# A change to a kernel

A Trainium2 kernel in Tile. Each change is traced through the code before it is run; then its result is given, and at the end why.

## The inputs

From the reference program:

~~~python
D_MODEL = 1024
BATCH = 1
SEQ = 512
DEPTH = 1
DEC_BATCH = 8
DEC_SEQ = 8
PAST_LEN = 4096
PAGE_SIZE = 128
P_DIM = 256
H_A = 4
DH_A = 64
E_A = 2 * DH_A
H_R = 4
K_R = 128
V_R = 128
HGRN_CHUNK = 32
Q_BLOCK = 128
N_GROUPS = 4
EXPERTS_PER_GROUP = 4
N_EXPERTS = N_GROUPS * EXPERTS_PER_GROUP
TOP_K = 2
D_EXPERT = 256
ROPE_THETA = 10000.0
EPS = 1e-6
NEG_INF = -1e30
ATT_WIDTH = H_A * E_A
REC_WIDTH = H_R * V_R
IN_WIDTHS = (2 * H_A * DH_A, 2 * H_A * DH_A, H_A * E_A, H_R * K_R, H_R * K_R, H_R * V_R, H_R * V_R, D_MODEL, D_MODEL)
D_IN = sum(IN_WIDTHS)
kernel_name = 'diffattn_hgrn2_hmoe_hybrid_step'
~~~

The reference program's inputs, by name, type and shape:

~~~text
x_prompt: float32 [1, 512, 1024]
x_sample: float32 [8, 8, 1024]
p_prompt: float32 [1, 1, 512, 256]
p_sample: float32 [1, 8, 8, 256]
cache_k: float32 [1, 320, 128, 4, 2, 64]
cache_v: float32 [1, 320, 128, 4, 128]
state_hgrn: float32 [1, 8, 4, 128, 128]
page_table: int32 [8, 32]
g_mix: float32 [1, 1024]
w_in: float32 [1, 1024, 5632]
lam: float32 [1, 4, 64]
g_subln: float32 [1, 128]
lb_param: float32 [2, 512]
g_rec: float32 [1, 128]
w_branch_a: float32 [1, 512, 1024]
w_branch_r: float32 [1, 512, 1024]
w_out: float32 [1, 1024, 1024]
g_ffn: float32 [1, 1024]
w_route_group: float32 [1, 1024, 4]
b_route_group: float32 [1, 4]
w_route_expert: float32 [1, 1024, 16]
b_route_expert: float32 [1, 16]
w_exp_gate: float32 [1, 16, 1024, 256]
w_exp_up: float32 [1, 16, 1024, 256]
w_exp_down: float32 [1, 16, 256, 1024]
g_ple: float32 [1, 1024]
w_ple_gate: float32 [1, 1024, 1024]
w_ple: float32 [1, 256, 1024]
g_final: float32 [1024]
~~~

## The kernel

This version passes the check below. Parts that the changes do not touch are left out, as marked.

~~~python
from collections import defaultdict
from contextlib import ExitStack
import numpy as np
import concourse.bass as bass
import concourse.tile as tile
from concourse import mybir
F32 = mybir.dt.float32
F32R = mybir.dt.float32r
BF = mybir.dt.bfloat16
I32 = mybir.dt.int32
AF = mybir.ActivationFunctionType
ALU = mybir.AluOpType
AX = mybir.AxisListType
PSUM = bass.MemoryType.PSUM
D = 1024
SEQ = 512
NB = 8
T = 8
# ... lines 19 to 23 left out
H = 4
# ... lines 25 to 29 left out
NE = 16
# ... lines 31 to 86 left out
NV = 5
VW = 1
KA = 4
KG = 5
# ... lines 91 to 110 stand in the diff
    base = {"q": 0, "k": 512, "v": 1024, "qr": 1536, "fr": 2048, "ir": 2560, "gr": 3072, "ga": 3584, "gg": 4608}
    order = [("q", h) for h in range(4)]
    gates = [("ga", m) for m in range(8)] + [("gg", m) for m in reversed(range(8))]
    for x in ORDER:
        if isinstance(x, int):
            order, gates = order + gates[:x], gates[x:]
        else:
            order += [("k", x[1]), ("v", x[1])] if x[0] == "kv" else [(w, x[1]) for w in ("fr", "qr", "ir", "gr")]
# ... lines 119 to 131 left out
def wkey(tl):
    return ("e", tl) if tl < NE else ("f", tl - NE)
def _horder():
    r = []
    for tl in range(NE + 2):
        k, b = wkey(tl), wkey(tl - 1)
        now = [(*k, q) for q in range(4)] if tl <= NE else []
        then = [(*b, q) for q in (4, 5)] if tl else []
        r += now[:2] + then[:1] + now[2:] + then[1:]
    return r + [("pg", k) for k in range(8)]
HORDER = _horder()
class Event:
    def __init__(self):
        self.t = None
class Lane:
    def __init__(self, gen, prio, t=0.0):
        self.gen, self.prio, self.t, self.wait, self.done, self.eng = gen, prio, t, None, Event(), None
def _free(ap):
    return int(np.prod(ap.shape[1:]))
class Engine:
    def __init__(self, k, eng, cost):
        self.k, self.eng, self.cost, self.clk, self.last = k, eng, cost, 0.0, None
    def __getattr__(self, name):
        f = getattr(self.eng, name)
        def g(*a, **kw):
            lane = self.k.lane
            if "dma" in name:
                out = kw.get("out", a[0] if a else None)
# ... lines 160 to 162 left out
            else:
                hop = 0.0 if lane.eng is None else (0.0 if self is self.k.pe else 0.06) if lane.eng is self else HOP
# ... lines 165 to 197 left out
class Kern:
    def __init__(self, tc, a, o):
# ... lines 200 to 203 left out
        nc.raw = r
# ... lines 205 to 210 left out
        self.lanes, self.lane = [], None
        self.cap, self.used, self.bufs = {}, {}, {}
        self.sure, self.held = {"qkv": 2, "attn": 5, "hgrn": 3}, 0
    def spawn(self, gen, prio):
        l = Lane(gen, prio, self.lane.t if self.lane else 0.0)
        self.lanes.append(l)
        return l.done
    def run_lanes(self, until=None):
        while self.lanes if until is None else any(e.t is None for e in until):
            ok = [l for l in self.lanes if self.can(l)]
            if not ok:
                raise RuntimeError(f"lanes stuck: {[(l.gen.__name__, l.wait) for l in self.lanes]} {self.used}")
            now = [l for l in ok if l.t <= self.pe.clk]
            if now:
                l = min(now, key=lambda x: x.prio)
            else:
                l = min(ok, key=lambda x: x.t)
                self.pe.clk = l.t
            self.lane = l
            try:
                w = next(l.gen)
                l.wait = w
            except StopIteration:
                l.done.t = l.t
                self.lanes.remove(l)
            self.lane = None
    def can(self, l):
        w = l.wait
        if w is None:
            return True
        if isinstance(w, Event):
            if w.t is None:
                return False
            l.t = max(l.t, w.t)
            l.wait = None
            return True
# ... lines 247 to 258 stand in the diff
        ev.t = self.lane.t
    def free(self, tag, n=1):
        self.used[tag] -= n
        assert self.used[tag] >= 0
    def take(self, tag):
        self.used[tag] += 1
        assert self.used[tag] <= self.cap[tag], tag
    def pool(self, st, name, tags, **kw):
        p = st.enter_context(self.tc.tile_pool(name=name, bufs=1, **kw))
        for k, v in tags.items():
            self.cap[k], self.used[k], self.bufs[k] = v, 0, v
            self.pools[k] = p
    def tl(self, tag, shape, dt=F32):
        self.n += 1
        self.take(tag)
        return self.pools[tag].tile(list(shape), dt, name=f"{tag}_{self.n}", tag=tag, bufs=self.bufs[tag])
    def f(self, dt=F32, w=NT):
        return self.tl("F", [128, w], dt)
    def t(self, pool, shape, dt=F32, tag=None):
        self.n += 1
        return pool.tile(list(shape), dt, name=f"{tag}_{self.n}", tag=tag)
    def small(self, shape, dt=F32, tag="sm"):
        self.n += 1
        w = int(np.prod(shape[1:]))
        return (self.pQ if w > 32 else self.pS).tile(list(shape), dt, name=f"{tag}_{self.n}", tag=f"{tag}{w}", bufs=8 if tag == "sm" and w <= 16 else 4 if tag == "oh" else 1 if tag in ("al", "w", "wx", "d") else 2)
    def cb(self, k):
        o, n = COFF[k]
        return (self.constc if k in CC else self.constb)[:, o:o + n]
    def aside(self, f):
        t, eng = self.lane.t, self.lane.eng
        f()
        e, self.lane.t, self.lane.eng = self.lane.t + HOP2, t, eng
        return e
    def split(self, hi, lo, src):
        self.nc.scalar.copy(hi, src)
        self.nc.vector.tensor_tensor(lo, src, hi.bitcast(F32), op=ALU.subtract)
    def rstd(self, ss, n, shape):
# ... lines 296 to 298 left out
        x, ti, y, tm = (self.pS.tile(list(shape), d, name=f"{t}_{self.n}", tag=f"{t}{w}", bufs=4)
# ... lines 300 to 306 left out
        for _ in range(3):
# ... lines 308 to 335 left out
    def setup_rest(self):
# ... lines 337 to 371 left out
        hg = self.t(self.pK, [128, 1], F32, "hgrec")
# ... lines 373 to 375 left out
    def lane_start(self):
# ... lines 377 to 379 left out
        ones = self.t(self.pK, [128, 128], F32, "ones")
        nc.raw.vector.memset(ones, 1.0)
        nc.raw.scalar.activation(self.small([128, 1]), ones[:, 0:1], AF.Exp)
        self.ones = ones
        self.xh, self.xl = [], []
        xr, ar = [], []
# ... lines 386 to 394 left out
        self.constb = self.t(self.pK, [128, ncb], F32, "constb")
# ... lines 396 to 458 left out
    def issue_w(self, j):
        i, c = j // 2, slice(j % 2 * 512, j % 2 * 512 + 512)
        raw = self.tl("raw", [128, 512])
# ... lines 462 to 475 left out
    def lane_wsplit(self):
        for i in range(60):
            yield self.wrev[2 * i]
            kind, j = CHUNKS[i]
            if kind != "out" or j not in HYS:
                yield ("hi", 1)
                yield ("lo", 1)
                hi, lo = self.tl("hi", [128, 1024], F32R), self.tl("lo", [128, 1024], F32R)
            else:
                yield self.midev
                yield ("Hy", 2)
                hi, lo = self.tl("Hy", [128, 1024], F32R), self.tl("Hy", [128, 1024], F32R)
# ... lines 488 to 494 left out
    def in_proj(self, i):
# ... lines 496 to 499 left out
        hi, lo = (x.rearrange("p (k c) -> p k c", k=8) for x in self.wsp[c])
        z, late = None, []
        gate = IN_ORDER[i][0] in ("gg", "ga")
        for n in range(2):
            yield ("in", 1)
            ps = self.tl("in", [128, 512])
# ... lines 506 to 640 left out
    def lane_attn(self):
# ... lines 642 to 648 left out
        for h in range(4):
            yield self.hev[h]
            for qb in range(4):
# ... lines 652 to 661 left out
                for c in range(2):
                    s = s2[c]
                    nc.vector.tensor_tensor(s[:, n - 128:n], s[:, n - 128:n], self.cb("causal"), op=ALU.add)
                    mx = self.small([128, 1])
# ... lines 666 to 787 left out
    def lane_values(self):
        nc = self.nc
        acc = self.tl("acc", [128, 4, 128])
# ... lines 791 to 822 left out
    def finish_batch(self, b):
        nc = self.nc
        ob = self.ob[b]
        on = self.small([128, 128])
        bm = self.small([64, 128])
        sm, sl = self.sm[b % 3], self.sl[b % 3]
        xm, xt = self.xm, self.small([128, 32])
# ... lines 830 to 890 left out
        self.at = [self.t(self.pR, [128, 128], F32, f"at{i}") for i in range(2)]
# ... lines 892 to 896 left out
    def split_y(self, b, h):
        yield ("H", 1)
        hl = self.tl("H", [128, 2, NT], F32R)
        y = self.y[b, h]
        if b:
            self.split(hl[:, 0], hl[:, 1], y)
        else:
            self.split(hl[:, 0, :SEQ], hl[:, 1, :SEQ], y[:, :SEQ])
            self.split(hl[:, 0, SEQ:], hl[:, 1, SEQ:], self.yas[:, h])
        self.free("F")
        self.ysp[b, h] = hl
        self.set(self.yev[b, h])
    def branches(self):
# ... lines 910 to 913 left out
        for b in (1, 0):
            for m in range(8):
                i = CH_AT["br", (1 - b) * 4 + m // 2]
                yield self.wev[2 * i + 1]
                hi, lo = (x.rearrange("p (m k c) -> p m k c", m=2, k=4)[:, m % 2] for x in self.wsp[i])
                yield self.gev[b, m]
                g, gr = self.gt[b, m], self.gt[1, m]
                for n in range(2):
                    tag = "in" if self.midev.t is None else ("in", "in", "sc")[bank % 3]
                    bank += 1
                    yield (tag, 1)
                    ps = self.tl(tag, [128, 512])
                    for k in range(4):
                        yield self.yev[b, k]
                        yh, yl = self.ysp[b, k][:, 0], self.ysp[b, k][:, 1]
                        nc.tensor.matmul(ps[:, :HALF], hi[:, k], yh[:, sl[n]], start=k == 0, stop=False)
                        nc.tensor.matmul(ps[:, :HALF], hi[:, k], yl[:, sl[n]], start=False, stop=False)
                        nc.tensor.matmul(ps[:, :HALF], lo[:, k], yh[:, sl[n]], start=False, stop=k == 3)
                    self.aside(lambda: nc.vector.scalar_tensor_tensor(g[:, sl[n]], g[:, sl[n]], 1.0, ps[:, :HALF], op0=ALU.add, op1=ALU.mult))
                    self.free(tag)
                if m % 2:
                    self.free("hi")
                    self.free("lo")
                if b == 0:
# ... lines 938 to 944 stand in the diff
                    self.free("F", 2)
                    self.mg.append((h, l))
                    self.mgev[m].t = e
                self.set(self.brev[8 * (1 - b) + m])
            self.free("H", 4)
    def rows_setup(self):
        nc, a = self.nc, self.a
        W = self.tt
# ... lines 953 to 962 left out
        nc.vector.tensor_copy(cbf[:, 1], self.ones)
# ... lines 964 to 972 left out
    def grow_load(self, i, tag):
        g = self.tl(tag, [128, D])
        e = self.aside(lambda: (self.nc.gpsimd if i else self.nc.sync).dma_start(g, self.a["grows"][i:i + 1, :].to_broadcast([128, D])))
        self.grow[i] = g
        return e
    def lane_route(self, i):
        nc = self.nc
        t0, n = TOK[i]
        for j in range(2):
# ... lines 982 to 985 left out
            xs = x1[:n, j * 512:j * 512 + 512]
            hT = self.f(w=512)
            self.aside(lambda: nc.scalar.activation(hT[:n], xs, AF.Square, accum_out=self.ssq[:n, i, j:j + 1]))
            yield ("F", 1)
# ... lines 990 to 996 stand in the diff
            yield ("aux", 1)
            p = self.tl("aux", (128, 4, 128))
            for k in range(4):
                nc.tensor.transpose(p[:, k, :n], xs[:, k * 128:k * 128 + 128], self.cb("ident")[:n, :n])
            nc.scalar.copy(hT.rearrange("p (k t) -> p k t", k=4)[:, :, :n], p[:, :, :n])
            self.free("aux")
            if j:
                def rstd():
                    ss = self.ssq[:n, i, 0:1]
                    nc.vector.tensor_tensor(ss, ss, self.ssq[:n, i, 1:2], op=ALU.add)
                    self.rr[i] = yield from self.rstd(ss, D, [n, 1])
                er = self.spawn(rstd(), self.lane.prio)
# ... lines 1009 to 1021 left out
        self.set(self.lgev[i])
# ... lines 1023 to 1028 left out
        if self.routed == 5:
            for c, n, i in ((0, 128, 4), (512, 64, 1)):
                nc.gpsimd.dma_start(self.hf_d[c:c + i * n, D:].rearrange("(i p) c -> p i c", i=i), self.rc[:n, c // 128:c // 128 + i])
            self.free("H")
    def lane_mdma(self):
        yield self.plev
        for i, key in enumerate(HORDER):
            if i < NMR + 2:
                yield self.wrev[min(119, MPACE[0] + int(i * MPACE[1]))]
            if key == ("f", 0, 0):
                yield self.ovev
                self.expert(0)
            if key == ("e", 8, 0):
                yield self.pwev
                yield ("H", 1)
                self.plt = self.tl("H", [128, 2, NT])
                self.hres = 0
# ... lines 1046 to 1065 stand in the diff
            self.set(self.xgev[tl])
            self.lane.t -= 1.5
    def lane_further(self, j):
        self.expert(j)
        for q in range(6):
            yield from self.mload(("f", j, q))
    def run(self):
        tc, nc = self.tc, self.nc
        EV = lambda n: [Event() for _ in range(n)]
        self.pools = {}
        self.go, self.kvgo, self.rbev, self.qev, self.newev, self.slev, self.slev2, self.ovev, self.kvend = EV(9)
        self.xev, self.wrev, self.wev, self.zev, self.kev, self.vev = EV(8), EV(120), EV(120), EV(44), EV(128), EV(128)
        self.xev1, self.hev, self.accev, self.finev, self.ptev = EV(10), EV(4), EV(NB), EV(NB), EV(4 * NB)
        self.cbev, self.midev, self.setev, self.inev, self.gatego, self.outev, self.plev, self.gapev, self.pwev, self.growev = EV(10)
# ... lines 1080 to 1086 stand in the diff
        self.gsev, self.gev, self.gt = EV(44), {(b, m): Event() for b in range(2) for m in range(8)}, {}
        self.yev, self.ysp = {(b, h): Event() for b in range(2) for h in range(4)}, {}
        self.grow, self.x1, self.routed, self.rr = {}, [], 0, {}
        self.mrev, self.mwev = defaultdict(Event), defaultdict(Event)
        self.mraw, self.mw, self.xg, self.xs, self.hid, self.pw = {}, {}, {}, {}, {}, {}
        self.xgev, self.xsev, self.hidev = EV(NTL), EV(NTL), EV(NTL)
        tiles = list(range(NE + 1))
        with ExitStack() as ctx:
            self.ctx = ctx
            ctx.enter_context(tc.manual_schedule())
            one = lambda st, name, **k: st.enter_context(tc.tile_pool(name=name, bufs=1, **k))
            self.pK, self.pS = one(ctx, "pK"), one(ctx, "pS")
            dram = one(ctx, "dr", space=bass.MemoryType.DRAM)
            self.hf_d = dram.tile([NT, D + 2], F32, name="hf_d")
            self.g_d = dram.tile([44, 128, NT], F32, name="g_d")
            self.y_d = dram.tile([NTL * 128, D], F32, name="y_d")
            self.pool(ctx, "pH", {"H": 8}, side="right")
            self.c1 = ExitStack()
            self.pool(ctx, "psA", {"in": 2, "sc": 2, "acc": 1, "aux": 3}, space=PSUM)
            self.ca, ck = ExitStack(), ExitStack()
            self.pJ = one(self.ca, "pJ")
            self.pool(self.ca, "pA", {**CAPS, "raw": 3, "hi": 2, "lo": 2})
            self.pR, self.pQ = one(ck, "pR"), one(ck, "pQ")
            self.pool(ck, "pKV", {"K": NK, "V": NV, "P": 1, "pt": 2, "ob": 2, "raw2": 3, "S": 5})
            mid, gap, alls = [self.inev], [], []
            lanes = [(self.lane_start(), 0), (self.lane_wdma(), 0), (self.lane_kv(), 0), (self.lane_setup(), 0),
# ... lines 1113 to 1117 left out
            for k, (g, w) in enumerate(lanes):
                e = self.spawn(g, k)
                alls.append(e)
                if w:
                    (None, mid, gap)[w].append(e)
# ... lines 1123 to 1136 stand in the diff
    def lane_pv(self):
        nc = self.nc
        for h in range(4):
            ss = self.small([128, 4], F32, "pss")
            for qb in range(4):
# ... lines 1142 to 1153 left out
                self.used["p0"] -= 1
                nc.scalar.copy(pts[:, :n], pt[:, :qb + 1].rearrange("p k t -> p (k t)"))
# ... lines 1156 to 1161 left out
                def end():
                    scr = self.small([128, 128])
                    nc.scalar.copy(y[:, qb * 128:qb * 128 + 128], po)
# ... lines 1165 to 1174 left out
            r = yield from self.rstd(ss, E, [128, 4])
# ... lines 1176 to 1350 left out
    def lane_dispatch(self):
        nc, W = self.nc, self.tt
        V = nc.vector
        for e in self.lgev:
# ... lines 1355 to 1358 left out
        def argmax(v, oh, tag):
            m, eq, ix = W(tag, 5), W("eq", 5, 4), W("ix", 5)
            V.reduce_max(m, v, axis=AX.X)
            V.tensor_tensor(eq, v, bc(m[:, :, None], 5, 4), op=ALU.is_ge)
            V.scalar_tensor_tensor(eq, eq, -64.0, bc(self.io64[:, None, :], 5, 4), op0=ALU.mult, op1=ALU.add)
            V.tensor_reduce(ix, eq, axis=AX.X, op=ALU.min)
# ... lines 1365 to 1371 left out
        V.reduce_sum(ls, tmp, axis=AX.X)
# ... lines 1373 to 1384 left out
        V.tensor_tensor(mb, oh[:, 0], oh[:, 1], op=ALU.add)
        yield
        yield ("aux", 2)
        pr = self.tl("aux", (128, 5, 16))
# ... lines 1389 to 1394 stand in the diff
        V.reduce_sum(r, R.rearrange("p c i e -> p (c i) e"), axis=AX.X)
        yield
        s4, q, rr, q0 = W("s4", 10, 4), W("q", 10), W("rr", 10), W("q0", 10)
        V.tensor_tensor(s4, bc(self.thr[:, None, :], 10, 4), bc(r[:, :, None], 10, 4), op=ALU.is_le)
        V.reduce_sum(q, s4, axis=AX.X)
# ... lines 1400 to 1414 left out
        self.slots = self.t(self.pK, [128, NTL], I32, "slots")
        lo = W("lo", 16)
        V.tensor_copy(lo, pi[:, 0:16])
# ... lines 1418 to 1423 stand in the diff
            nc.tensor.matmul(pn, self.ones_b, mb[:, i], start=i == 0, stop=i == 4)
        cnt, nov, inc, ovb, z16 = (W(t, 16) for t in ("cnt", "nov", "inc", "ovb", "z16"))
        V.memset(z16, 1.0)
# ... lines 1427 to 1432 left out
        V.tensor_tensor(ovb, inc, nov, op=ALU.subtract)
# ... lines 1434 to 1442 left out
        V.reduce_sum(ef, ge, axis=AX.X)
# ... lines 1444 to 1446 left out
        self.set(self.ovev)
# ... lines 1448 to 1450 left out
        V.reduce_sum(ob, R.rearrange("p c i e -> p (c i) e"), axis=AX.X)
# ... lines 1452 to 1466 left out
        self.set(self.slev2)
        yield
        V.tensor_tensor(R.rearrange("p c i e -> p (c i) e"), ohf, bc(io16[:, None, :], 10, 16), op=ALU.mult)
        V.reduce_sum(ex, R.rearrange("p c i e -> p (c i) e"), axis=AX.X)
        V.scalar_tensor_tensor(x, ex, 16.0, o, op0=ALU.subtract, op1=ALU.subtract)
# ... lines 1472 to 1479 left out
        V.tensor_tensor(eg, lg[:, :, 0:4], bc(gm[:, :, None], 5, 4), op=ALU.subtract)
        V.tensor_tensor(d, v2, v1, op=ALU.subtract)
# ... lines 1482 to 1485 left out
        V.reduce_sum(se, eg, axis=AX.X)
        V.scalar_tensor_tensor(se, d, 1.0, se, op0=ALU.add, op1=ALU.mult)
        V.reciprocal(wt[:, :, 0], se)
        V.tensor_tensor(wt[:, :, 1], wt[:, :, 0], d, op=ALU.mult)
        self.wt = wt
        yield self.pwev
# ... lines 1492 to 1501 stand in the diff
        q = key[-1]
        src = a["w_pg" if pg else "w_gu" if q < 4 else "w_dn"]
        if pg:
            src = src[q]
        elif key[0] == "e":
            src = src[key[1], q % 4]
        else:
            src = src[bass.ds(self.fe[key[1]], 1), q % 4].rearrange("o p n -> (o p) n")
# ... lines 1510 to 1529 stand in the diff
            for c in range(2):
                nc.gpsimd.indirect_dma_start(out=y[c][:n], out_offset=None, in_=self.y_d,
# ... lines 1532 to 1538 stand in the diff
            for c in range(2):
                nc.vector.scalar_tensor_tensor(x[:n, s], ys[i][c][:n, s], self.wt[:n, i, c:c + 1], x[:n, s], op0=ALU.mult, op1=ALU.add)
            nc.scalar.activation(ys[i][1][:n, s], x[:n, s], AF.Square, accum_out=ss[i][:, h:h + 1])
        def turn(i, h):
            n = TOK[i][1]
            if h == 0:
                xs[i] = self.tl("xs", [128, 2, 8, 128], F32R)
# ... lines 1546 to 1549 left out
            nc.scalar.copy(xs[i][:, 0, 4 * h:4 * h + 4, :n], p[:, :, :n])
            return p
        def low(i, h, p):
            n, g = TOK[i][1], slice(4 * h, 4 * h + 4)
            nc.vector.tensor_tensor(xs[i][:, 1, g, :n], p[:, :, :n], xs[i][:, 0, g, :n].bitcast(F32), op=ALU.subtract)
            self.free("sc")
        def mul(i, j, k0, k1):
            n = TOK[i][1]
            if k0 == 0:
                ps[i, j] = self.tl("in", [128, 512])
            for k in range(k0, k1):
                wh, wl = (w[:, j * 512:j * 512 + 512] for w in self.mw["pg", k])
                for a, w, s, e in ((0, wh, k == 0, False), (0, wl, False, False), (1, wh, False, k == 7)):
                    nc.tensor.matmul(ps[i, j][:n], xs[i][:, a, k, :n], w, start=s, stop=e)
            if (j, k1) == (1, 8):
                self.free("xs")
        def factor(i):
# ... lines 1567 to 1569 left out
            r = yield from self.rstd(ss[i][:, 0:1], D, [n, 1])
            yield
            nc.vector.tensor_scalar(ss[i][:, 1:2], r, 0.5, None, op0=ALU.mult)
        def gate(i, j):
            n = TOK[i][1]
            nc.scalar.activation(ys[i][0][:n, half(j)], ps[i, j][:n], AF.Tanh, scale=ss[i][:, 1:2])
# ... lines 1576 to 1581 left out
        def last(i):
# ... lines 1583 to 1585 left out
            r2[i] = yield from self.rstd(ss[i][:, 2:3], D, [n, 1])
        def store(i):
            t0, n = TOK[i]
            th = ys[i][0]
            nc.vector.scalar_tensor_tensor(th[:n], self.x1[i][:n], r2[i], self.grow[1][:n], op0=ALU.mult, op1=ALU.mult)
            nc.sync.dma_start(self.o["y"][t0:t0 + n, :], th[:n])
        def mixed(gens, rest):
            gens, rest = list(gens), list(rest)
            while gens or rest:
                for g in list(gens):
# ... lines 1596 to 1599 left out
                if rest:
                    rest.pop(0)()
# ... lines 1602 to 1634 left out
    def further(self):
        nc, tc = self.nc, self.tc
        keep = self.lanes, dict(self.used)
        self.lanes, self.inner = [], True
        nov = nc.raw.values_load(self.ovx[0:1, MAXOV:MAXOV + 1], min_val=0, max_val=MAXOV)
        with ExitStack() as si:
            for j in range(1, MAXOV):
                si.enter_context(tc.If(nov > j))
                self.spawn(self.lane_further(j), 0)
                self.spawn(self.lane_mx([NE + j]), 1)
# ... lines 1645 to 1651 stand in the diff
            self.nc.vector.tensor_tensor(
                q[:, :, a].rearrange("p x (t c) -> p x t c", c=2),
                self.qrep.rearrange("p h d n -> p (h d) n")[:, :, b * T:b * T + T, None].to_broadcast([128, 8, T, 2]),
                self.cb("camask")[:, None, None, 2 * a:2 * a + 2].to_broadcast([128, 8, T, 2]), op=ALU.mult)
    def lane_zero(self):
# ... lines 1657 to 1661 left out
        nc.sync.dma_start(self.y_d[(NE + 1) * 128:, :].rearrange("(p j) (a n) -> p (j a) n", a=2, p=128),
                          z[:, None, :].to_broadcast([128, 2 * MAXOV - 2, 512]))
        self.free("G")
    def lane_x1(self):
        nc = self.nc
        yield self.yev[0, 3]
        for i, (t0, n) in enumerate(TOK):
            yield ("H", 1)
            x1 = self.tl("H", [128, D])
            self.x1ev[i].t = self.aside(lambda: nc.sync.dma_start(x1[:n], self.a["xtok"][t0:t0 + n, :]))
            self.x1.append(x1)
        yield ("H", 1)
        self.grow_load(0, "H")
        self.set(self.growev)
    def out_add(self, i, j, ps):
        n = TOK[i][1]
        xs = self.x1[i][:n, j * 512:j * 512 + 512]
        self.xev1[2 * i + j].t = self.aside(lambda: self.nc.vector.tensor_tensor(xs, xs, ps[:n], op=ALU.add))
    def out_mul(self, i, j, k, ps):
# ... lines 1681 to 1683 left out
        for m, w, st, sp in ((mh, wh, k == 0, False), (mh, wl, False, False), (ml, wh, False, k == 7)):
            self.nc.tensor.matmul(ps[:n], m[:, t0:t0 + n], w, start=st, stop=sp)
    def lane_out(self):
        yield self.midev
        tags = ("acc", "sc", "aux", "aux", "aux")
        ps = []
        for t in tags:
            yield (t, 1)
            ps.append(self.tl(t, [128, 512]))
        for c in range(4):
# ... lines 1694 to 1696 left out
            for i in range(5):
                for k in (2 * c, 2 * c + 1):
                    self.out_mul(i, 0, k, ps[i])
                if c == 3:
                    yield self.x1ev[i]
                    self.out_add(i, 0, ps[i])
                    self.free(tags[i])
                yield
            self.free("hi")
            self.free("lo")
        self.set(self.outev)
    def out_second(self):
# ... lines 1709 to 1716 left out
        ps = {}
# ... lines 1718 to 1720 left out
        for c in range(4, 4 + NE2):
            yield self.wev[2 * CH_AT["out", c] + 1]
            for i in range(5):
                if c == 4:
                    yield from bank(i)
                for k in (2 * c - 8, 2 * c - 7):
                    self.out_mul(i, 1, k, ps[i])
                yield
            drop(c)
        for i in range(5):
            if NE2 == 0:
                yield from bank(i)
            for c in range(4 + NE2, 8):
                yield self.wev[2 * CH_AT["out", c] + 1] if i == 0 else None
                for k in (2 * c - 8, 2 * c - 7):
                    self.out_mul(i, 1, k, ps[i])
            self.out_add(i, 1, ps[i])
# ... lines 1738 to 1741 left out
    def lane_ple(self):
        nc, a = self.nc, self.a
        yield self.midev
        raw = self.plw = [self.tl("mr", [128, D]) for _ in range(2)]
        rp = [self.tt(f"rp{k}", NT) for k in range(2)]
        for k in range(2):
            nc.sync.dma_start(raw[k], a["w_pl"][:, k])
            nc.sync.dma_start(rp[k], a["pT"][:, k])
        self.set(self.plev)
        yield self.xev1[PEV]
        for i in range(NPE):
            yield from self.ple_mul(i, raw, rp, "mr")
            self.mres -= 1
        self.set(self.pwev)
    def ple_mul(self, i, raw, rp, tag):
        nc, (t0, n) = self.nc, TOK[i]
        b = ("in", "sc")[i % 2]
        ps = []
        for j in range(2):
            yield (b, 1)
            p = self.tl(b, [128, 512])
            for k in range(2):
                yield
                nc.tensor.matmul(p[:n], rp[k][:, t0:t0 + n], raw[k][:, j * 512:j * 512 + 512], start=k == 0, stop=k == 1)
            ps.append(p)
        yield (tag, 1)
        o = self.pw[i] = self.tl(tag, [128, D])
        for j, p in enumerate(ps):
            self.aside(lambda: nc.scalar.copy(o[:n, j * 512:j * 512 + 512], p[:n]))
            self.free(b)
    def lane_yr(self):
        yield self.inev
        for h in range(4):
            yield self.yrev[h]
            yield from self.split_y(1, h)
    def lane_gap(self, waits):
# ... lines 1778 to 1821 stand in the diff
        def mt(t, g):
            if t >= nt:
                return
            tl = tiles[t]
            if g == 0:
                yield self.xgev[tl]
                yield ("xs", 1)
                xs[t] = self.tl("xs", [128, 2, 8, 128], F32R)
            yield ("sc", 1)
            p = self.tl("sc", (128, 4, 128))
            for k in range(4):
                c0 = (4 * g + k) * 128
# ... lines 1834 to 1843 stand in the diff
                yield ("in", 1)
                ps[t] = self.tl("in", [128, 512])
            w = yield from need(key)
            for k in range(2):
                wh, wl = (x[:, k * 512:k * 512 + 512] for x in w)
                x = xs[t][:, :, 2 * q + k]
                nc.tensor.matmul(ps[t], x[:, 0], wh, start=q + k == 0, stop=False)
                nc.tensor.matmul(ps[t], x[:, 0], wl, start=False, stop=False)
                nc.tensor.matmul(ps[t], x[:, 1], wh, start=False, stop=q + k == 4)
            drop(key)
# ... lines 1854 to 1859 stand in the diff
                nc.scalar.activation(h[:, 0], ps[t][:, :DE], AF.Tanh, scale=xr[t][:, 0:1])
                nc.vector.scalar_tensor_tensor(h[:, 0], h[:, 0], 1.0, ps[t][:, :DE], op0=ALU.add, op1=ALU.mult)
                nc.vector.scalar_tensor_tensor(h[:, 1], h[:, 0], xr[t][:, 1:2], ps[t][:, DE:], op0=ALU.mult, op1=ALU.mult)
            self.aside(f)
            self.free("in")
        def turn(t):
# ... lines 1866 to 1869 left out
            for k in range(2):
                nc.tensor.transpose(p[:, k], hid[t][:, 1, k * 128:k * 128 + 128], self.cb("ident"))
            yield ("hs", 1)
            h = hs[t] = self.tl("hs", [128, 2, 2, 128], F32R)
            self.aside(lambda: self.split(h[:, 0], h[:, 1], p))
            self.free("sc")
            self.free("hd")
        def dn(t, c):
            if t < 0:
                return
            tl = tiles[t]
# ... lines 1881 to 1889 stand in the diff
            p = self.tl(tag, [128, 512])
            for k in range(2):
                wh, wl = (x[:, k * 512:k * 512 + 512] for x in w)
                nc.tensor.matmul(p, hs[t][:, 0, k], wh, start=k == 0, stop=False)
                nc.tensor.matmul(p, hs[t][:, 0, k], wl, start=False, stop=False)
                nc.tensor.matmul(p, hs[t][:, 1, k], wh, start=False, stop=k == 1)
            drop(key)
            self.aside(lambda: nc.scalar.copy(y[t][:, c * 512:c * 512 + 512], p))
            self.free(tag)
# ... lines 1899 to 1905 stand in the diff
        for g in range(2):
            yield from mt(0, g)
        for t in range(nt):
            for o in STEP:
                yield from ops[o](t)
                yield
        yield from turn(nt - 1)
        for c in range(2):
            yield from sp()
            yield from dn(nt - 1, c)
        if not self.inner:
            while todo:
                yield from self.wsplit(todo.pop(0))
    def expert(self, j):
        self.fe[j] = self.nc.raw.values_load(self.ovx[0:1, j:j + 1], engines=[mybir.EngineType.SP], min_val=0, max_val=NE - 1)
def host(inputs):
# ... lines 1922 to 1925 left out
    xt = np.concatenate([x["x_prompt"].reshape(SEQ, D), x["x_sample"].reshape(NB * T, D)], 0)
    r["xtok"] = f(xt)
    r["xT"] = part(xt.T)
# ... lines 1929 to 1932 left out
    kc = x["cache_k"][0].reshape(-1, 64, 2, H, 2, 2, 32)
# ... lines 1934 to 1942 left out
    wr = np.concatenate([x["w_route_group"][0], x["w_route_expert"][0], np.zeros((D, 12), np.float32)], 1)
# ... lines 1944 to 1949 left out
    r["w_gu"] = f(gu.reshape(NE, 4, 2, 128, 512).transpose(0, 1, 3, 2, 4).reshape(NE, 4, 128, 1024))
    r["w_dn"] = f(x["w_exp_down"][0].reshape(NE, 2, 128, 2, 512).transpose(0, 3, 2, 1, 4).reshape(NE, 2, 128, 1024))
    r["w_pg"] = f(x["w_ple_gate"][0].reshape(8, 128, D))
# ... lines 1953 to 1956 left out
    r["constb"] = f(np.concatenate([CONST[k] for k in CB], 1))
    return r
OUTS = {"y": (NT, D), "k": (NT, 512), "v": (NT, 512), "sp": (128, 4, 128), "ss": (128, 4, NB, 128)}
# ... lines 1960 to 1977 left out
~~~

## The check

Each version is built for the chip and then run in the instruction-level simulator with its race detector on. The run must end, and the outputs must be finite and agree with the reference within bounds. A version can fail by a data race, a semaphore race, a deadlock, NaN or inf, wrong values, a read of memory that it has not written, or a refusal by the build. The simulator fills memory that was never written with NaN and refuses most reads of bytes that still belong to an earlier tile. Tile gives a tile its slot at its first write; tiles of one tag take their slots in the order in which the code first writes them, while other ready work may be reordered; a deadlock over slots is found when the kernel is built. The race detector takes semaphore waits and drains, with what follows from them, as order. Queue order serves between TensorE's matmuls and transposes, except in the row-tile case below; on another engine it does not order a compute instruction's write after an earlier compute instruction's read, whatever the distance. It also counts as data races, when nothing orders them, two engines on one PSUM bank and 32-partition quadrant, reads included; two matmuls from different row tiles of one tiling mode into one bank and quadrant; and two Pool instructions in which different Q7 cores both read or both write the same 16 partitions, the cores being counted from each operand's start partition. A wait on an engine's compute instruction covers its earlier compute instructions. Most reads of SBUF or PSUM bytes last written under another tensor's name are refused, padding included.

## Change 1, to the kernel above

~~~diff
--- before.py
+++ after.py
@@ -91,20 +91,18 @@
 NMR = 15
 NHY = 2
 NE2 = 1
-PT = ("X", "Xo", "mro")
+PT = ("X", "X", "H")
 NPE = 2
 PEV = 9
-NMW = 10
+NMW = 12
 NY = 3
-YT = "Yo",
 MPACE = 98, 1
 HYS = 4, 7
-NMX = 0
-NX = 2
+NX = 3
+NWARM = 3, 4
 SWITCH = 0.0
 HOP, HOP2, DLAT = 0.2, 0.2, 2.0
 PA, PB = 0.066, 2050
-PLO = []
 STEP = "satsbxsmcssdsnhy"
 NG = 5
 def _in_cols():
@@ -247,12 +245,12 @@
         if callable(w):
             return w() is not None
         return self.used[w[0]] + (w[1]() if callable(w[1]) else w[1]) <= self.cap[w[0]]
-    def pick(self, *tags, n=1):
+    def pick(self, *tags, n=1, keep=()):
         def f():
             for t in tags:
-                if (t[-1] == "o" if self.inner else t[-1] != "o" or self.fev.t is not None):
-                    if self.used.get(t, 0) + n <= self.cap.get(t, 0) - (0 if self.gapev.t is None else self.mres if t == "mr" else self.hres if t == "H" else 0):
-                        return t
+                r = 0 if self.gapev.t is None else self.mres if t == "mr" else self.hres if t == "H" else 0
+                if self.used.get(t, 0) + n <= self.cap.get(t, 0) - r - (2 if t in keep else 0):
+                    return t
             return None
         return f
     def set(self, ev):
@@ -938,7 +936,7 @@
                     yield ("F", 2)
                     h, l = self.f(F32R), self.f(F32R)
                     def merge():
-                        nc.gpsimd.tensor_tensor(g, g, gr, op=ALU.add)
+                        nc.vector.tensor_tensor(g, g, gr, op=ALU.add)
                         nc.scalar.activation(h, g, AF.Copy, scale=0.5)
                         nc.vector.scalar_tensor_tensor(l, g, 0.5, h.bitcast(F32), op0=ALU.mult, op1=ALU.subtract)
                     e = self.aside(merge)
@@ -990,7 +988,7 @@
             yield self.growev
             hg = self.f(w=512)
             def store():
-                nc.gpsimd.tensor_tensor(hg[:n], xs, self.grow[0][:n, j * 512:j * 512 + 512], op=ALU.mult)
+                nc.vector.tensor_tensor(hg[:n], xs, self.grow[0][:n, j * 512:j * 512 + 512], op=ALU.mult)
                 nc.gpsimd.dma_start(self.hf_d[t0:t0 + n, j * 512:j * 512 + 512], hg[:n])
             self.aside(store)
             self.free("F")
@@ -1046,20 +1044,28 @@
                 self.aside(lambda: self.nc.sync.dma_start(self.plt, self.a["pT"]))
             yield from self.mload(key)
     def lane_msplit(self, keys):
+        nc = self.nc
         yield self.gapev
         for key in keys:
-            yield from self.wsplit(key, True)
+            yield from self.wtake(key)
+            self.aside(lambda: nc.scalar.copy(self.mw[key][0], self.mraw[key][0]))
+        yield self.slev
+        for key in keys:
+            hi, lo = self.mw[key]
+            raw, tag = self.mraw[key]
+            self.aside(lambda: nc.vector.tensor_tensor(lo, raw, hi.bitcast(F32), op=ALU.subtract))
+            self.free(tag)
+            self.set(self.mwev[key])
+            yield
     def lane_mx(self, tiles):
         nc = self.nc
         yield self.gapev
         yield self.slev
         for tl in tiles:
-            if tl == NE:
+            if tl >= NE:
                 yield self.slev2
-            w = self.pick("X", "Xo")
-            yield w
-            tag = self.xt[tl] = w()
-            x = self.tl(tag, [128, D + 2])
+            yield ("X", 1)
+            x = self.tl("X", [128, D + 2])
             nc.gpsimd.indirect_dma_start(out=x, out_offset=None, in_=self.hf_d,
                                          in_offset=bass.IndirectOffsetOnAxis(ap=self.slots[:, tl:tl + 1], axis=0))
             self.xg[tl] = x
@@ -1080,7 +1086,7 @@
         self.mgev, self.brev, self.x1ev, self.yrev = EV(8), EV(16), EV(5), EV(4)
         self.fe = {}
         self.dispev, self.mres, self.hres, self.nbank = Event(), NPE, 1, 0
-        self.lgev, self.fev, self.inner, self.mwt, self.xt = EV(5), Event(), False, {}, {}
+        self.lgev, self.x0ev, self.inner, self.mwt = EV(5), Event(), False, {}
         self.qbd = {}
         self.pev, self.pc, self.hpev, self.hp, self.y = EV(16), [], EV(4), {}, {}
         self.wraw, self.wsp, self.z, self.ks, self.vs_ = [], [], {}, [], []
@@ -1123,14 +1129,13 @@
             alls.append(self.spawn(self.lane_mid(mid, ck), 8))
             alls.append(self.spawn(self.lane_gap(gap), 8))
             self.spawn(self.lane_mdma(), 0)
-            self.spawn(self.lane_msplit(HORDER[:NG]), 10)
+            self.spawn(self.lane_msplit(HORDER[:NG]), 1)
             self.spawn(self.lane_mx(tiles), 1)
-            self.run_lanes(alls + self.xgev[:1])
+            moe = self.spawn(self.lane_moe(tiles, HORDER[NG:]), 1)
+            self.spawn(self.lane_rest(moe), 0)
+            self.run_lanes()
             self.further()
-            for l in self.lanes:
-                l.prio = min(l.prio, 1)
-            moe = self.spawn(self.lane_moe(tiles, HORDER), 1)
-            self.spawn(self.lane_tail(moe), 0)
+            self.spawn(self.lane_tail(), 0)
             self.run_lanes()
     def more(self, n, who=None):
         return ("F", lambda: n + sum(v for k, v in self.sure.items() if k != who))
@@ -1389,6 +1394,7 @@
         nc.tensor.matmul(pr.rearrange("p i e -> p (i e)"), self.upper_b, mb.rearrange("p i e -> p (i e)"), start=True, stop=False, skip_group_check=True)
         for j in range(4):
             nc.tensor.matmul(pr[:, j + 1:], self.ones_b, bc(mb[:, j:j + 1], 4 - j, 16), start=False, stop=j == 3, skip_group_check=True)
+        self.warm(NWARM[0])
         R, r = W("R", 2, 5, 16), W("r", 10)
         V.tensor_tensor(R, oh, bc(pr[:, None], 2, 5, 16), op=ALU.mult)
         self.free("aux")
@@ -1418,6 +1424,8 @@
         V.scalar_tensor_tensor(self.slots[:, 0:16], pi[:, 16:32], 128.0, lo, op0=ALU.mult, op1=ALU.add)
         self.free("aux")
         self.set(self.slev)
+        self.warm(NWARM[1])
+        yield self.x0ev
         yield ("aux", 1)
         pn = self.tl("aux", (128, 16))
         for i in range(5):
@@ -1492,10 +1500,17 @@
         self.c1.close()
         self.pool(self.ctx, "pN", {"hd": 2, "hs": 2, "Yo": NY}, side="right")
         self.set(self.dispev)
+    def warm(self, n):
+        def f():
+            p = self.tl("acc", [128, 512])
+            for _ in range(n):
+                self.nc.tensor.matmul(p, self.ones, self.constb[:, :512], start=True, stop=True)
+            self.free("acc")
+        self.aside(f)
     def mload(self, key):
         a = self.a
         pg = key[0] == "pg"
-        w = self.pick(*(("mr", "mro") if pg else ("H", "mr", "mx", "mro") if self.gapev.t is not None else ("mr", "H")))
+        w = self.pick(*(("mr", "mro") if pg else ("H", "mr", "mro") if self.gapev.t is not None else ("mr", "H")))
         yield w
         tag = w()
         raw = self.tl(tag, [128, 1024])
@@ -1510,20 +1525,17 @@
         t = self.aside(lambda: self.nc.sync.dma_start(raw, src))
         self.mraw[key] = raw, tag
         self.mrev[key].t = t
-    def lane_tail(self, moe):
-        nc = self.nc
-        yield self.mwev["f", 0, 5]
-        yield self.mrev["pg", 0]
+    def lane_rest(self, moe):
         yield moe
         yield self.mwev["pg", 7]
         for i, t in zip(range(NPE, 5), PT):
             yield from self.ple_mul(i, self.plw, [self.plt[:, k] for k in range(2)], t)
         self.free("mr", 2)
-        k = min(10, NMR - 2 - max(0, 14 - NMW - NMX))
-        yield ("mr", k)
-        yield ("mro", 1)
-        yield ("X", 10 - k)
-        rt = ["mr"] * k + ["X"] * (10 - k)
+    def lane_tail(self):
+        nc = self.nc
+        room = {t: self.cap[t] - self.used[t] for t in ("mr", "mro", "X", "mw")}
+        rt = [t for t in room for _ in range(room[t])][:10]
+        yield None
         ys, ss, xs, ps, r2 = [], [], {}, {}, {}
         for i, (t0, n) in enumerate(TOK):
             y = [self.tl(t, [128, D]) for t in rt[2 * i:2 * i + 2]]
@@ -1532,7 +1544,7 @@
                                              in_offset=bass.IndirectOffsetOnAxis(ap=self.rows[:n, c * 5 + i:c * 5 + i + 1], axis=0))
             ys.append(y)
             ss.append(self.small([128, 4], F32, f"s4{i}_")[:n])
-        self.grow_load(1, "mro")
+        self.grow_load(1, "H")
         half = lambda h: slice(h * 512, h * 512 + 512)
         def add(i, h):
             n, x, s = TOK[i][1], self.x1[i], half(h)
@@ -1645,7 +1657,7 @@
                 self.spawn(self.lane_moe([NE + j], [("f", j, q) for q in (0, 1, 2, 3, 4, 5)]), 2)
                 self.run_lanes()
         assert self.used == keep[1]
-        self.lanes, self.inner, self.fev.t = keep[0], False, 0.0
+        self.lanes, self.inner = keep[0], False
     def query(self, b):
         q = self.qbd[b] = self.t(self.pQ, [128, 8, 2, 16], F32, f"qbd{b % 2}")
         for a in range(2):
@@ -1778,44 +1790,45 @@
         for w in waits:
             yield w
         self.ca.close()
-        self.pool(self.ctx, "pXg", {"X": NX, "Xo": 1, "mro": 2})
-        self.pool(self.ctx, "pM", {"mw": NMW, "mwo": 2, "mx": NMX, "xs": 2})
+        self.pool(self.ctx, "pXg", {"X": NX, "mro": 2})
+        self.pool(self.ctx, "pM", {"mw": NMW, "xs": 2})
         self.set(self.gapev)
-    def wsplit(self, key, pool=False):
-        nc = self.nc
+    def wtake(self, key):
         yield self.mrev[key]
-        pg = key[0] == "pg"
-        w = self.pick("mw", "mwo", *(("mx", "mr") if pg else ()), n=2)
+        w = self.wroom(key)
         yield w
         tag = self.mwt[key] = w()
-        hi, lo = self.mw[key] = [self.tl(tag, [128, 1024], F32R) for _ in range(2)]
+        self.mw[key] = [self.tl(tag, [128, 1024], F32R) for _ in range(2)]
+    def wroom(self, key):
+        pg = key[0] == "pg"
+        return self.pick("mw", *(("mr",) if pg else ()), n=2, keep=("mw",) if pg else ())
+    def wsplit(self, key):
+        nc = self.nc
+        yield from self.wtake(key)
+        hi, lo = self.mw[key]
         raw, tag = self.mraw[key]
         def split():
-            if pg:
+            if key[0] == "pg":
                 g = self.smalls[:, SM["g_ple"][0] + key[1]:][:, 0:1]
                 nc.scalar.activation(hi, raw, AF.Copy, scale=g)
                 nc.vector.scalar_tensor_tensor(lo, raw, g, hi.bitcast(F32), op0=ALU.mult, op1=ALU.subtract)
             else:
-                nc.scalar.copy(hi, raw)
-                (nc.gpsimd if pool else nc.vector).tensor_tensor(lo, raw, hi.bitcast(F32), op=ALU.subtract)
-        if self.dispev.t is None:
-            split()
-        else:
-            self.aside(split)
+                self.split(hi, lo, raw)
+        self.aside(split)
         self.free(tag)
         self.set(self.mwev[key])
     def lane_moe(self, tiles, keys):
         nc = self.nc
         nt = len(tiles)
-        todo = [k for k in keys if k not in self.mw]
-        xs, xr, ps, hid, hs, y, yt, count = {}, {}, {}, {}, {}, {}, {}, [0]
+        todo = list(keys)
+        xs, xr, ps, hid, hs, y = {}, {}, {}, {}, {}, {}
         def sp():
-            if todo and self.mrev[todo[0]].t is not None and self.pick("mw", "mwo", *(("mx", "mr") if todo[0][0] == "pg" else ()), n=2)() is not None:
-                count[0] += 1
-                yield from self.wsplit(todo.pop(0), count[0] % 6 in PLO)
+            if todo and self.mrev[todo[0]].t is not None and self.wroom(todo[0])() is not None:
+                yield from self.wsplit(todo.pop(0))
         def need(key):
             while key in todo:
                 yield from self.wsplit(todo.pop(0))
+            yield self.mwev[key]
             return self.mw[key]
         def drop(key):
             self.free(self.mwt[key], 2)
@@ -1834,10 +1847,12 @@
                 nc.tensor.transpose(p[:, k], self.xg[tl][:, c0:c0 + 128], self.cb("ident"))
             self.aside(lambda: self.split(xs[t][:, 0, 4 * g:4 * g + 4], xs[t][:, 1, 4 * g:4 * g + 4], p))
             self.free("sc")
+            if t == 0 and g and not self.inner:
+                self.set(self.x0ev)
             if g:
                 xr[t] = self.small([128, 2], F32, "xr")
                 self.aside(lambda: nc.gpsimd.tensor_copy(xr[t], self.xg[tl][:, D:]))
-                self.free(self.xt[tl])
+                self.free("X")
         def gu(t, q):
             key = (*wkey(tiles[t]), q)
             if q == 0:
@@ -1854,6 +1869,7 @@
             if q == 3:
                 self.free("xs")
         def act(t):
+            yield self.dispev
             yield ("hd", 1)
             h = hid[t] = self.tl("hd", [128, 2, DE])
             def f():
@@ -1881,9 +1897,8 @@
             key = (*wkey(tl), 4 + c)
             w = yield from need(key)
             if c == 0:
-                yt[t] = "Yo" if self.inner else YT[t % len(YT)]
-                yield (yt[t], 1)
-                y[t] = self.tl(yt[t], [128, D])
+                yield ("Yo", 1)
+                y[t] = self.tl("Yo", [128, D])
             self.nbank += 1
             tag = "aux" if self.nbank % 4 else "acc"
             yield (tag, 1)
@@ -1899,7 +1914,7 @@
             if c:
                 self.free("hs")
                 self.aside(lambda: nc.sync.dma_start(self.y_d[tl * 128:tl * 128 + 128, :], y[t]))
-                self.free(yt.pop(t))
+                self.free("Yo")
         ops = {"a": lambda t: gu(t, 0), "b": lambda t: gu(t, 1), "c": lambda t: gu(t, 2), "d": lambda t: gu(t, 3),
                "x": lambda t: mt(t + 1, 0), "y": lambda t: mt(t + 1, 1), "h": act, "t": lambda t: turn(t - 1),
                "m": lambda t: dn(t - 1, 0), "n": lambda t: dn(t - 1, 1), "s": lambda t: sp()}
~~~

### Trace

1. The hunks in order.
- Constants: `PT` becomes X, X, H; `NMW` 12; `NX` 3; `NWARM` is new; `YT`, `NMX` and `PLO` go.
- `pick`: drops the "o" rule and gains `keep`.
- `merge` and `store`: Pool to VectorE.
- `lane_msplit`: all hi copies, then `slev`, then all lo subtractions. `lane_mx`: tag X only.
- `run`: main MoE and `lane_rest` before `further`, `lane_tail` after.
- Dispatch: two `warm` calls on "acc" and a wait on `x0ev`.
- `mload`, tail, `further`: tags "mr", "mro", "X", "H", "mw" and the room count.
- Pools and split helpers: X, mro, mw, xs; `wtake`, `wroom`, `need`.
- `lane_moe`: sets `x0ev`, waits on `dispev` in `act`, uses only Yo.

2. Space. Before: mw 10 + mwo 2 = 12 tiles of 4 KiB, X 2 + Xo 1 = 3, mro 2, mx 0. After: mw 12, X 3, mro 2. Yo was already `NY` = 3. The totals are equal, so nothing grows.

3. Engine moves. `nc.vector.tensor_tensor(g, g, gr, op=ALU.add)` and the `hg` product have SBUF operands, which VectorE may read and write. Pool still issues the store DMA of `hg`; Tile orders it behind the new writer.

4. `lane_msplit`. `NG` = 5 keys take 10 of 12 mw tiles. Could `lane_moe` take the slots of key 4 first? `mrev` is set in load order, this lane was spawned before `lane_moe`, and at equal priority `min` takes the earlier lane. Even with one pair for HORDER[5] the sum is 12. `need` does `yield self.mwev[key]`, set after the lo subtraction, so both parts are issued before a matmul reads them. Each raw is freed only after that subtraction. Closed.

5. Does the later freeing of raws starve anything? Before `gapev`, loads may fill "mr": 15 less `plw` 2 leaves 13. `ple_mul` then waits at `yield (tag, 1)` holding both "in" banks. `slev` does not depend on it; after `slev`, five raws come back. By then `gapev` is set, and `pick` subtracts `mres` = 2, so `lane_mdma` cannot eat the two that ple needs.

6. The new cycle candidate: `act` waits on `dispev`; dispatch waits on `pwev` before setting it; `pwev` needs `ple_mul(0)`, which wants two "in" of cap 2; `gu(0,0)` holds one "in" until `act`. If `gu` took a bank between ple's first and second, the lanes would be stuck. `lane_ple` starts at `xev1[9]`, the last `out_add`. `gu` needs `xgev[0]`, hence `slev`, hence every `lgev`, hence the routing that follows x1 plus several VectorE rounds of dispatch. Ple's first half is four matmuls and so comes much earlier. If it then waits for mr it already has both banks, and `gu` waits until step 5 frees it. For `i` = 1 it needs two "sc": `mt` returns its bank in the same step, `turn` comes only after `act`, and `act` holds none. No cycle, provided that timing holds; some of these lanes' lines are left out.

7. `x0ev`. Dispatch waits for it after `self.free("aux")`, holding none of the printed bank tags. It is set in `mt(0, 1)`, which needs `xgev[0]`, one xs and one sc. Of the events that dispatch sets, the gather of tile 0 needs only `slev`, set before the wait. Tile 16 needs `slev2`, later, but tile 0 does not. Closed.

8. `warm`. It takes "acc" without a yield; `take` asserts cap 1. `lane_out` used acc and freed it before routing could end; `dn` uses acc only after `act`, so after `dispev`, which follows both warm calls. `warm` frees it at once. Operands `self.ones` and `self.constb[:, :512]` are in pK; ones is memset in `lane_start`, and constb is loaded in lines left out. Its width `ncb` is not printed; `host` concatenates full blocks for it. One 512-column fp32 output fits one bank, both matmul operands are fp32, and nobody reads the bank. Its next tenant starts with `start=True`.

9. mw at the pg keys. `keep` lets pg use mw only while used + 2 <= 10, so at least two mw tiles stay. With x pg pairs in mr and 8 - x in mw, the tail's room is mr 15 - 2 - 2x and mw 12 - 2(8 - x): together 9. With mro 2 and X 1 that makes 12, so `rt` always has its ten. For x = 3: mr 7, mro 2, X 1. The 13 counts two `pw` tiles in mr, after `self.free("mr", 2)` for `plw`. The pg splits finish: after the last drop, five go to mw and three to mr, 6 + 4 + at most a few raws <= 15.

10. X and H. `lane_rest` puts `pw[2]` and `pw[3]` in X, after all 17 gathers are freed: 2 of 3. H: five x1, `plt`, `pw[4]` = 7 of 8; row 0 of grow was freed at `routed == 5`. `grow_load(1, "H")` takes the eighth, within cap, provided left-out lines keep no further H.

11. `further`. Each inner trip has one X (freed in `mt`), two or more mw, the remaining mr, mro and one H. j = 1: `s` splits key 0, `a` consumes and drops it, the next `s` takes key 1, and so on to key 3 at `d`. A following `s` takes key 4; key 5 follows after `dn` drops 4. A single pair suffices. `dispev` is already set, hd/hs/Yo are free. `lane_mx` accepts NE + j with `tl >= NE`. All takes are returned, so `assert self.used == keep[1]` holds. Last j = MAXOV - 1 is the same. The Ifs now stand after the main experts and before the gathers of `y_d`, whose accesses Tile tracks in that order.

12. Slot reuse. Every `tl` follows a Python-level `free` that stands after the last issue using the old tile, so a new first write waits only on earlier-issued work; no cycle over SP or Pool order arises. The tail's y tiles in mr, mro and X are fully written in the rows `[:n]` that are read. The mw slots get fp32 tiles only by allocation, under their own name. Removed names `xt`, `fev`, `mx`, `mwo` have no printed remaining use.

13. Weighing. The riskiest point is the lane order around `pwev`, `dispev` and the "in" banks; it closes because `yield self.xev1[PEV]` precedes `slev` by the whole routing, and both banks are held through the mr wait. The riskiest new access is the warm read of constb, whose width is unseen. No printed line shows a failure; the forecast is a pass, with a small remainder for a stuck build.

Verdict before the run: it passes the check (chance of passing: 77 in 100).

### Result

The version deadlocked.

~~~text
DeadlockException: Deadlock detected!
Tile H_1992_11494 (needed by I-11483, BassTileConditionalBlock from kernel.py::1652) is waiting for a slot of tag 'H' of pool 'pH' (bufs=8); only 6 of that tag's slots are held (by H_1262_8424, H_1263_8426, H_1264_8428, H_1265_8430, H_1331_8826, H_1991_11466), but this control-flow block can't start until as many are free as its body uses.
If the tiles on a line above must be live at the same time, raise bufs= for their tag or give some of them another tag.
  line 1989, in kernel: with tile.TileContext(nc) as tc:
~~~

## Trying a fix

The block traced by `further` (message line 1652) waits for 'H' slots: 6 of 8 are held, so two free ones do not suffice. Likely holders are five `x1` tiles and `pw[4]`, placed there by `PT`. Step 11 counted one H at a time through `used`; the build needs, before the block starts, all the slots that its body uses. The change set this off by dropping `pick`'s "o" rule, so the inner `mload` takes H first. The same slip stands at X (`pw[2]`, `pw[3]`), at mr (`pw`, pg pairs) and at mw (pg pairs). A repair must give the Ifs tags without long-lived tenants: mro, Xo, mwo. Splitting X and mw keeps the new order; main experts may borrow these slots, since they return them before the Ifs.

~~~diff
--- before.py
+++ after.py
@@ -95,9 +95,9 @@
 NPE = 2
 PEV = 9
-NMW = 12
+NMW = 10
 NY = 3
 MPACE = 98, 1
 HYS = 4, 7
-NX = 3
+NX = 2
 NWARM = 3, 4
 SWITCH = 0.0
@@ -246,9 +246,11 @@
             return w() is not None
         return self.used[w[0]] + (w[1]() if callable(w[1]) else w[1]) <= self.cap[w[0]]
-    def pick(self, *tags, n=1, keep=()):
+    def pick(self, *tags, n=1):
         def f():
             for t in tags:
+                if self.inner and t[-1] != "o":
+                    continue
                 r = 0 if self.gapev.t is None else self.mres if t == "mr" else self.hres if t == "H" else 0
-                if self.used.get(t, 0) + n <= self.cap.get(t, 0) - r - (2 if t in keep else 0):
+                if self.used.get(t, 0) + n <= self.cap.get(t, 0) - r:
                     return t
             return None
@@ -1065,6 +1067,8 @@
             if tl >= NE:
                 yield self.slev2
-            yield ("X", 1)
-            x = self.tl("X", [128, D + 2])
+            w = self.pick("X", "Xo")
+            yield w
+            tag = self.xt[tl] = w()
+            x = self.tl(tag, [128, D + 2])
             nc.gpsimd.indirect_dma_start(out=x, out_offset=None, in_=self.hf_d,
                                          in_offset=bass.IndirectOffsetOnAxis(ap=self.slots[:, tl:tl + 1], axis=0))
@@ -1087,5 +1091,5 @@
         self.fe = {}
         self.dispev, self.mres, self.hres, self.nbank = Event(), NPE, 1, 0
-        self.lgev, self.x0ev, self.inner, self.mwt = EV(5), Event(), False, {}
+        self.lgev, self.x0ev, self.inner, self.mwt, self.xt = EV(5), Event(), False, {}, {}
         self.qbd = {}
         self.pev, self.pc, self.hpev, self.hp, self.y = EV(16), [], EV(4), {}, {}
@@ -1534,5 +1538,5 @@
     def lane_tail(self):
         nc = self.nc
-        room = {t: self.cap[t] - self.used[t] for t in ("mr", "mro", "X", "mw")}
+        room = {t: self.cap[t] - self.used[t] for t in ("mr", "mro", "X", "Xo", "mw", "mwo")}
         rt = [t for t in room for _ in range(room[t])][:10]
         yield None
@@ -1791,6 +1795,6 @@
             yield w
         self.ca.close()
-        self.pool(self.ctx, "pXg", {"X": NX, "mro": 2})
-        self.pool(self.ctx, "pM", {"mw": NMW, "xs": 2})
+        self.pool(self.ctx, "pXg", {"X": NX, "Xo": 1, "mro": 2})
+        self.pool(self.ctx, "pM", {"mw": NMW, "mwo": 2, "xs": 2})
         self.set(self.gapev)
     def wtake(self, key):
@@ -1802,5 +1806,5 @@
     def wroom(self, key):
         pg = key[0] == "pg"
-        return self.pick("mw", *(("mr",) if pg else ()), n=2, keep=("mw",) if pg else ())
+        return self.pick("mw", "mr" if pg else "mwo", n=2)
     def wsplit(self, key):
         nc = self.nc
@@ -1853,5 +1857,5 @@
                 xr[t] = self.small([128, 2], F32, "xr")
                 self.aside(lambda: nc.gpsimd.tensor_copy(xr[t], self.xg[tl][:, D:]))
-                self.free("X")
+                self.free(self.xt[tl])
         def gu(t, q):
             key = (*wkey(tiles[t]), q)
~~~

The Ifs now draw loads, gathers and weight pairs only from mro, Xo and mwo, which hold nothing by then; their other printed tags are returned too. Space is unchanged: X 2 + 1, mw 10 + 2. The last room stays at twelve slots for ten tiles, and one pair suffices inside. The risk is another shared tag or an ordering fault that the deadlock hid, such as the warm matmuls or a left-out accessor. A pass is likelier than not. Chance of passing: 77 in 100.

The patched version passed the check.

The run confirms that the deadlock is gone with inner loads, gathers and weight pairs on mro, Xo and mwo; it was not run on a chip. The patch cures the fault for the check. It gives up the merging of the X and mw tags and the `keep` margin, but not the new order of the lanes. The X and mw hunks were not run apart, so that these tags would have failed is not proven. Reserved tags are one repair and not the only one, as the "must" above has it: the message also offers a larger `bufs=`, and a tag with tenants serves while enough of its slots stay free.

## Why change 1 failed

The deciding rule comes from the message: a block under `tc.If(nov > j)` starts only when the slots that its body uses are free. `x1` cannot be released first, because `lane_tail`, issued after the block, still reads it. Before the change the "o" rule in `pick` kept the inner loads off H. How a body is counted is not printed; six mro loads per trip pass with two slots, so it is not the plain sum.

On a chip. The build stops while the instructions are being ordered, so no program exists and nothing reaches a chip.

The trace in hindsight. Step 11 went wrong. It allowed each inner trip "the remaining mr, mro and one H" and counted slots only with `used` and `cap`, taking and returning one tile at a time. It assumed that the builder gives slots inside an If in the same way.

Step 12 repeated this: "a new first write waits only on earlier-issued work". For a block, the body's slots are wanted at its start, while holders such as `x1` wait for readers issued after it. Step 13 then sought the risk in the lane order.

The diff gave the warning. The removed line `t[-1] == "o" if self.inner else t[-1] != "o" or self.fev.t is not None` kept Xo, mwo and mro for the inner trips until `fev` was set. Step 2 saw only equal totals when Xo and mwo merged into X and mw. The patched version brings these tags back, yet lets the main experts use them before the block.

Step 10's seven H tiles stand by the kernel's own counter; the message shows six held in the build. Likely `plt`, which no printed line frees, was already released after its last reader.

To carry over. When a change alters the tags that a conditional block's body draws on, or the tiles held across the block, list each tag the body allocates and every tile of that tag held across the block. The builder wants the body's slots free at its start, whatever the kernel's own counters say.
